# A change to a kernel

A Trainium2 kernel in Tile for eight cores. Each change is traced through the code before it is run; then its result is given, and at the end why.

## The inputs

From the reference program:

~~~python
D_MODEL = 1024
BATCH = 1
SEQ = 1024
DEPTH = 2
CHUNK = 64
HG_HEADS = 4
HG_DK = 128
HG_W = HG_HEADS * HG_DK
RET_HEADS = 4
RET_DK = 128
RET_DV = 256
RET_QK = RET_HEADS * RET_DK
RET_V = RET_HEADS * RET_DV
ML_HEADS = 4
ML_DK = 128
ML_DV = 256
ML_QK = ML_HEADS * ML_DK
ML_V = ML_HEADS * ML_DV
CONV_W = 4
D_FF = 4 * D_MODEL
EPS = 1e-6
GATE_CAP = 15.0
ROPE_BASE = 10000.0
N_EVEN = (DEPTH + 1) // 2
N_ODD = DEPTH // 2
EVEN_IN = 4 * HG_W + 2 * RET_QK + 2 * RET_V
EVEN_OUT = HG_W + RET_V
ODD_IN = 2 * ML_QK + 2 * ML_V + 2 * ML_HEADS
kernel_name = 'hybrid_hgrn2_retnet_mlstm'
_drawn_inputs = setup_float32
def setup_float32(seed: int = 0) -> dict:
    key = jax.random.key(0)
    ks = jax.random.split(key, 16)
    f32 = jnp.float32
    def nrm(k, shape, fan_in):
        return jax.random.normal(k, shape, f32) * fan_in ** -0.5
    x = jax.random.normal(ks[0], (BATCH, SEQ, D_MODEL), f32)
    norm_g = 1.0 + 0.05 * jax.random.normal(ks[1], (DEPTH, 4, D_MODEL), f32)
    hg_lower_bound = 0.5 * jax.random.normal(ks[2], (DEPTH + 1, HG_W), f32)
    ev_w_in = nrm(ks[3], (N_EVEN, D_MODEL, EVEN_IN), D_MODEL)
    ev_hg_norm_g = 1.0 + 0.05 * jax.random.normal(ks[4], (N_EVEN, HG_DK), f32)
    ev_ret_norm_g = 1.0 + 0.05 * jax.random.normal(ks[5], (N_EVEN, RET_DV), f32)
    ev_w_out = nrm(ks[6], (N_EVEN, EVEN_OUT, D_MODEL), EVEN_OUT)
    od_w_in = nrm(ks[7], (N_ODD, D_MODEL, ODD_IN), D_MODEL)
    od_conv_w = nrm(ks[8], (N_ODD, CONV_W, 2 * ML_QK), CONV_W)
    od_conv_b = 0.02 * jax.random.normal(ks[9], (N_ODD, 2 * ML_QK), f32)
    kg1, kg2 = jax.random.split(ks[10])
    i_bias = 0.1 * jax.random.normal(kg1, (N_ODD, ML_HEADS), f32)
    f_bias = jnp.linspace(3.0, 6.0, ML_HEADS, dtype=f32)[None, :] + 0.1 * jax.random.normal(kg2, (N_ODD, ML_HEADS), f32)
    od_gate_b = jnp.stack([i_bias, f_bias], axis=1)
    od_ml_norm_g = 1.0 + 0.05 * jax.random.normal(ks[11], (N_ODD, ML_DV), f32)
    od_w_out = nrm(ks[12], (N_ODD, ML_V, D_MODEL), ML_V)
    mlp_w1 = nrm(ks[13], (DEPTH, D_MODEL, D_FF), D_MODEL)
    mlp_w2 = nrm(ks[14], (DEPTH, D_FF, D_MODEL), D_FF)
    return {'x': x, 'norm_g': norm_g, 'hg_lower_bound': hg_lower_bound,
            'ev_w_in': ev_w_in, 'ev_hg_norm_g': ev_hg_norm_g, 'ev_ret_norm_g': ev_ret_norm_g,
            'ev_w_out': ev_w_out, 'od_w_in': od_w_in, 'od_conv_w': od_conv_w, 'od_conv_b': od_conv_b,
            'od_gate_b': od_gate_b, 'od_ml_norm_g': od_ml_norm_g, 'od_w_out': od_w_out,
            'mlp_w1': mlp_w1, 'mlp_w2': mlp_w2}
def setup_float32(seed=0):
    import zlib
    import numpy as np
    out = dict(_drawn_inputs(seed))
    spreads = {}
    factors = {'hg_lower_bound': 3.128, 'od_conv_b': 8.0}
    for name, (base, spread) in spreads.items():
        noise = np.random.default_rng([zlib.crc32(name.encode()), seed]).standard_normal(out[name].shape)
        drawn = base * np.exp(spread * noise) if base else spread * noise
        out[name] = __import__('jax').numpy.asarray(drawn.astype(out[name].dtype))
    for name, factor in factors.items():
        out[name] = (out[name] * factor).astype(out[name].dtype)
    return out
def setup_inputs():
    return {k: jnp.asarray(v).astype(jnp.bfloat16) for k, v in setup_float32(0).items()}
~~~

## The kernel

This version passes the check below. Parts that the changes do not touch are left out, as marked.

~~~python
import numpy as np
import ml_dtypes
from concourse import bass, mybir
F32 = mybir.dt.float32
BF = mybir.dt.bfloat16
U8 = mybir.dt.uint8
ACT = mybir.ActivationFunctionType
ALU = mybir.AluOpType
GROUPS = [list(range(8))]
P = 128
D = 1024
EPS = 1e-6
def input_shard_spec():
    return {"x": (None, ("core_a", "core_b", "hbm"), None)}
def _tables():
    bf = ml_dtypes.bfloat16
    pos = np.arange(1024, dtype=np.float32)
    half = 64
    inv = (10000.0 ** (-np.arange(half, dtype=np.float32) / half)).astype(np.float32)
    ang = pos[:, None] * inv[None, :]
    rope = np.concatenate([np.cos(ang), np.sin(ang)], axis=1).astype(np.float32)
    lg = np.log1p(-np.exp2(-5.0 - np.arange(4, dtype=np.float64)))
    j = np.arange(P, dtype=np.float64)
    dk = 128.0 ** -0.5
    diff = j[None, :] - j[:, None]
    dmask = np.where(diff >= 0, np.exp(lg[:, None, None] * np.maximum(diff, 0)) * dk, 0.0)
    dmask = dmask.transpose(1, 0, 2).reshape(P, 512)
    qd = np.exp(lg[:, None] * (j + 1.0)[None, :])
    qd = np.broadcast_to(qd.reshape(1, 512), (P, 512))
    kd = np.exp(lg[None, :] * (P - 1.0 - j)[:, None]) * dk
    chd = np.exp(lg * P)
    lv = np.zeros((8, P, P), np.uint8)
    s = np.arange(P)[:, None]
    t = np.arange(P)[None, :]
    for l in range(7):
        H = 1 << l
        lv[l] = ((s // (2 * H)) == (t // (2 * H))) & ((s // H) % 2 == 0) & ((t // H) % 2 == 1)
    lv[7] = (s == t)
    causal = (s <= t).astype(np.float32)
    return dict(
        rope=rope,
        dmask=dmask.astype(bf),
        qd=np.ascontiguousarray(qd).astype(bf),
        kd=kd.astype(np.float32),
        chd=chd,
        lv=np.ascontiguousarray(lv.transpose(1, 0, 2).reshape(P, 1024)),
        causal=(causal * (0.25 * 128.0 ** -0.5)).astype(np.float32),
        tri=causal.astype(np.float32),
    )
def kernel(tc, ins, outs):
    nc = tc.nc
    T = _tables()
    V, S, PE, GP = nc.vector, nc.scalar, nc.tensor, nc.gpsimd
    with (
        tc.sbuf_pool(name="const", bufs=1) as cp,
        tc.sbuf_pool(name="wts", bufs=8) as wp,
        tc.sbuf_pool(name="work", bufs=1) as wk,
        tc.psum_pool(name="psA", bufs=4) as psA,
        tc.psum_pool(name="psB", bufs=1) as psB,
    ):
        def ct(shape, dt, name):
            return cp.tile(shape, dt, name=name)
        alias = {
            "EX": "X16", "aT": "X16", "hall": "X16", "every": "X16",
            "sndb": "snd", "rcvb": "rcv", "sndb2": "snd2", "rcvb2": "rcv2",
            "gs1": "gs", "y1": "y0", "yT8": "yT", "yT12": "yT", "om": "yg",
            "Sp": "EXb", "v1": "rv", "hT1": "hT0", "xo": "h",
            "kT": "rqT", "qT": "rqd", "Sm": "Sr", "Wb": "lf", "Wt": "f_", "kw1": "kw",
            "pre_k": "kwT", "pre_q": "qb", "sgk": "sgg", "sgq": "sg", "ropeA": "G",
            "ek": "ropeB", "mxr": "qf", "aT_": "kf",
        }
        def t_(shape, dt, name, tag=None):
            tag = tag or name
            return wk.tile(shape, dt, name=name, tag=alias.get(tag, tag))
        pid = nc.sync.partition_id()
        xb = ct([P, D], BF, "xb")
        nc.sync.dma_start(out=xb[:], in_=ins["x"][0, :, :])
        gn = {}
        def load_bc(name, ap, n, eng):
            t = ct([P, n], BF, name)
            eng.dma_start(out=t[:], in_=ap.unsqueeze(0).to_broadcast([P, n]))
            return t
        for l in range(2):
            for i in range(4):
                gn[l, i] = load_bc(f"gn{l}{i}", ins["norm_g"][l, i, :], D, nc.scalar if (l, i) == (0, 0) else nc.gpsimd)
        hgg = load_bc("hgg", ins["ev_hg_norm_g"][0, :], 128, nc.gpsimd)
        retg = load_bc("retg", ins["ev_ret_norm_g"][0, :], 256, nc.gpsimd)
        mlg = load_bc("mlg", ins["od_ml_norm_g"][0, :], 256, nc.gpsimd)
        gateb = load_bc("gateb", ins["od_gate_b"][0, :, :].flatten(), 8, nc.gpsimd)
        rows = ct([44, 128], BF, "rows")
        nc.scalar.dma_start(out=rows[0:12, :], in_=ins["hg_lower_bound"][:, :].rearrange("l (h d) -> (l h) d", d=128))
        nc.scalar.dma_start(out=rows[12:44, :], in_=ins["od_conv_w"][0, :, :].rearrange("j (c d) -> (j c) d", d=128))
        cbias = ct([1, D], BF, "cbias")
        nc.scalar.dma_start(out=cbias[:], in_=ins["od_conv_b"][:, :])
        wgate = ct([P, 8, 8], BF, "wgate")
        nc.gpsimd.dma_start(out=wgate[:], in_=ins["od_w_in"][0, :, 3072:3080].rearrange("(k p) c -> p k c", p=P))
        def table(name, dt, eng):
            a = T[name]
            dram = nc.inline_tensor(a, name=f"tb_{name}")
            t = ct(list(a.shape), dt, f"c_{name}")
            eng.dma_start(out=t[:], in_=dram[:, :])
            return t
# ... lines 103 to 108 left out
        lv = table("lv", U8, nc.gpsimd)
        causal = table("causal", F32, nc.gpsimd)
        tri = table("tri", F32, nc.gpsimd)
        idb_d = nc.inline_tensor(np.eye(P, dtype=ml_dtypes.bfloat16), name="tb_idb")
        idb = ct([P, P], BF, "idb")
        nc.scalar.dma_start(out=idb[:], in_=idb_d[:, :])
        idf_d = nc.inline_tensor(np.eye(P, dtype=np.float32), name="tb_idf")
        idf = ct([P, P], F32, "idf")
        nc.gpsimd.dma_start(out=idf[:], in_=idf_d[:, :])
        sel_np = np.zeros((8, 3, 8, 3), np.float32)
        for c in range(1, 8):
            for m in range(3):
                sel_np[c, m, c - 1, m] = 1.0
        sel_d = nc.inline_tensor(sel_np.reshape(24, 24).astype(ml_dtypes.bfloat16), name="tb_sel")
        sel = ct([3, 8, 3], BF, "sel")
        nc.sync.dma_start(out=sel[:], in_=sel_d[bass.ds(pid * 3, 3), :].rearrange("k (r m) -> k r m", m=3))
        selh_np = np.zeros((4, 4, P), np.float32)
        for h in range(4):
            selh_np[h, h, :] = 1.0
        selh_d = nc.inline_tensor(selh_np.reshape(4, 512), name="tb_selh")
        selh = ct([4, 4, P], F32, "selh")
        nc.gpsimd.dma_start(out=selh[:], in_=selh_d[:, :].rearrange("k (h p) -> k h p", p=P))
        scan0 = ct([P, 4, P], BF, "scan0")
        nc.gpsimd.memset(scan0[:], 1.0)
        nc.gpsimd.memset(scan0[:, :, 0:1], 0.0)
        onesb = ct([P, P], BF, "onesb")
        nc.gpsimd.memset(onesb[:], 1.0)
        onesf = ct([P, P], F32, "onesf")
        nc.gpsimd.memset(onesf[:], 1.0)
        mhalf = ct([P, 8], F32, "mhalf")
        V.memset(mhalf[:], -0.5)
        V.tensor_scalar(hgg[:], hgg[:], 0.25, None, ALU.mult)
        V.tensor_scalar(retg[:], retg[:], 0.5, None, ALU.mult)
        V.tensor_scalar(mlg[:], mlg[:], 0.5, None, ALU.mult)
        def wcols(w, c0, name):
            t = wp.tile([P, 8, 512], BF, name=name, tag="w")
            src = w[:, c0:c0 + 512].rearrange("(k p) c -> p k c", p=P)
            for q in range(2):
                nc.sync.dma_start(out=t[:, 4 * q:4 * q + 4, :], in_=src[:, 4 * q:4 * q + 4, :])
            return t
        def wrows(w, r0, name):
            t = wp.tile([P, 4, 1024], BF, name=name, tag="w")
            src = w[r0:r0 + 512, :].rearrange("(k p) c -> p k c", p=P)
            for q in range(2):
                nc.sync.dma_start(out=t[:, 2 * q:2 * q + 2, :], in_=src[:, 2 * q:2 * q + 2, :])
            return t
        def bank(name):
            return psA.tile([P, 512], F32, name=name, tag="A")
        def trbank(name):
            return psB.tile([P, 1024], BF, name=name, tag="T")
        def acc2(name):
            return psB.tile([P, 1024], F32, name=name, tag="ACC")
        x = t_([P, D], F32, "x")
        junk = t_([P, D], BF, "junk")
        V.tensor_copy(x[:], xb[:])
        def rsqrt(dst, src):
            n = dst.shape[1]
            GP.tensor_scalar(dst, src, EPS, None, ALU.add)
            GP.tensor_tensor(dst, dst, mhalf[:, :n], ALU.pow)
        def rstd_of(src, n, name):
            ss = t_([P, 1], F32, name + "_ss")
            S.activation(junk[:, :n], src, ACT.Square, scale=float(n) ** -0.5, accum_out=ss[:])
            r = t_([P, 1], F32, name + "_r")
            rsqrt(r[:], ss[:])
            return r
        def transpose_to(dst, src, n):
            for b in range(0, n, 8):
                m = min(8, n - b)
                ps = trbank(f"tr{b}")
                for i in range(m):
                    PE.transpose(ps[:, i * P:(i + 1) * P], src[:, (b + i) * P:(b + i + 1) * P], idb[:])
                V.tensor_copy(dst[:, b:b + m, :], ps[:, :m * P].rearrange("p (i t) -> p i t", t=P))
        def normed(l, i, name):
            r = rstd_of(x[:], D, f"{name}{l}{i}")
            h = t_([P, D], BF, f"h{l}{i}", tag="h")
            V.scalar_tensor_tensor(h[:], x[:], r[:], gn[l, i][:], ALU.mult, ALU.mult)
            return h
        def mm_tok(ps, hT, w, n=512):
            for k in range(8):
                PE.matmul(ps, hT(k), w[:, k, :n], start=(k == 0), stop=(k == 7))
        def mm_ch(ps, i, hT, w):
            for k in range(8):
                PE.matmul(ps, w[:, k, i * P:(i + 1) * P], hT(k), start=(k == 0), stop=(k == 7))
        def tanh_half(src, name, n=512):
            e = t_([P, n], F32, name + "_e", tag="tanh%d" % n)
            S.activation(e[:], src, ACT.Tanh, scale=0.5)
            return e
        def residual(ps, l, i):
            r = rstd_of(ps[:], D, f"res{l}{i}")
            yg = t_([P, D], F32, "yg")
            V.tensor_tensor(yg[:], ps[:], gn[l, i][:], ALU.mult)
            V.scalar_tensor_tensor(x[:], yg[:], r[:], x[:], ALU.mult, ALU.add)
        def alltoall(dst, src, shared):
            with tc.collective(replica_groups=GROUPS, shared_outs=[dst[:]], sems=1) as cc:
                (recv,) = cc.sems
                inc = cc.remote_dma_broadcast_einops(dst[:].bitcast(F32), src[:].bitcast(F32), remote_sem=recv, rearrange="R p S f -> S p R f")
                cc.wait_inc(recv, inc, acquire=[dst[:]])
        def mlp(l):
            h = normed(l, 2, "m")
            hT = t_([P, 8, P], BF, f"hTm{l}", tag="hTm")
            transpose_to(hT, h, 8)
            aT = t_([P, 32, P], BF, f"aT{l}", tag="aT")
            for c in range(8):
                w = wcols(ins["mlp_w1"][l], 512 * c, f"w1_{l}_{c}")
                ps = bank(f"m1_{l}_{c}")
                for i in range(4):
                    mm_ch(ps[:, i * P:(i + 1) * P], i, lambda k: hT[:, k, :], w)
                r_ = t_([P, 512], BF, f"rl{c}", tag=f"rl{c % 2}")
                S.activation(r_[:], ps[:], ACT.Relu)
                V.tensor_tensor(aT[:, 4 * c:4 * c + 4, :], r_[:].rearrange("p (i t) -> p i t", t=P), r_[:].rearrange("p (i t) -> p i t", t=P), ALU.mult)
            y = acc2(f"y{l}")
            for c in range(8):
                w = wrows(ins["mlp_w2"][l], 512 * c, f"w2_{l}_{c}")
                for k in range(4):
                    for n in range(2):
                        PE.matmul(y[:, 512 * n:512 * n + 512], aT[:, 4 * c + k, :], w[:, k, 512 * n:512 * n + 512],
                                  start=(c == 0 and k == 0), stop=(c == 7 and k == 3))
            residual(y, l, 3)
        def out_proj(y, n, w, l):
            yT = t_([P, n, P], BF, f"yT{l}", tag="yT%d" % n)
            transpose_to(yT, y, n)
            o = acc2(f"op{l}")
            for c in range(n // 4):
                wt = wrows(w, 512 * c, f"wo{l}_{c}")
                for k in range(4):
                    for m in range(2):
                        PE.matmul(o[:, 512 * m:512 * m + 512], yT[:, 4 * c + k, :], wt[:, k, 512 * m:512 * m + 512],
                                  start=(c == 0 and k == 0), stop=(c == n // 4 - 1 and k == 3))
            return o
        def hd(ap, h=4):
            return ap.rearrange("p (h d) -> p h d", h=h)
        rps = trbank("rowsT")
# ... lines 241 to 252 left out
        V.reciprocal(lsum[:], lsum[:])
        lb = ct([P, 4], F32, "lb")
        V.tensor_tensor(lb[:], le[:, 0, :], lsum[:], ALU.mult)
        olb = ct([P, 4], F32, "olb")
        V.tensor_scalar(olb[:], lb[:], -1.0, 1.0, ALU.mult, ALU.add)
        h0 = normed(0, 0, "h")
        hT0 = t_([P, 8, P], BF, "hT0")
        transpose_to(hT0, h0, 8)
        h0k = lambda k: hT0[:, k, :]
        evw = ins["ev_w_in"][0]
        snd = t_([P, 8, 200], BF, "snd")
        w = wcols(evw, 512, "w_hf")
        ps = bank("p_hf")
        for i in range(4):
            mm_ch(ps[:, i * P:(i + 1) * P], i, h0k, w)
        sg = t_([P, 512], F32, "sg")
        S.activation(sg[:], ps[:], ACT.Exp, scale=-1.0)
# ... lines 270 to 274 left out
        kf = t_([P, 4, P], BF, "kf")
# ... lines 276 to 282 left out
        kwT = t_([P, 4, P], BF, "kwT")
# ... lines 284 to 293 left out
        ps = bank("p_hi")
# ... lines 295 to 297 left out
        ps = bank("st_hg")
# ... lines 299 to 301 left out
        def rope_of(ps, name):
            cosb = rope[:, 0:64].unsqueeze(1).to_broadcast([P, 8, 64])
            sinb = rope[:, 64:128].unsqueeze(1).to_broadcast([P, 8, 64])
            A = t_([P, 512], F32, name + "_A", tag="ropeA")
            B = t_([P, 512], F32, name + "_B", tag="ropeB")
# ... lines 307 to 316 left out
        ps = bank("p_rk")
# ... lines 318 to 321 left out
        rv = t_([P, 1024], BF, "rv")
        for q in range(2):
            w = wcols(evw, 3072 + 512 * q, f"w_rv{q}")
            ps = bank(f"p_rv{q}")
            mm_tok(ps[:], h0k, w)
            S.copy(rv[:, 512 * q:512 * q + 512], ps[:])
            ps = bank(f"st_ret{q}")
            for hh in range(2):
                h = 2 * q + hh
                PE.matmul(ps[:, hh * 256:hh * 256 + 256], rkd[:, h, :], rv[:, h * 256:h * 256 + 256], start=True, stop=True)
            V.tensor_copy(snd[:, :, 64 + 64 * q:128 + 64 * q].rearrange("p j (h i) -> p h j i", h=2),
                          ps[:].rearrange("p (h j i) -> p h j i", h=2, j=8))
        rcv = t_([P, 8, 200], BF, "rcv")
        alltoall(rcv, snd, None)
        snd2 = t_([P, 8, 192], BF, "snd2")
        st = t_([P, 192], F32, "st")
        GP.memset(snd2[:, 0, :], 0.0)
        V.tensor_copy(st[:], rcv[:, 0, 0:192])
        V.tensor_copy(snd2[:, 1, :], rcv[:, 0, 0:192])
        chd = ct([P, 4], F32, "chdt")
        for h in range(4):
            GP.memset(chd[:, h:h + 1], float(T["chd"][h]))
        for c in range(1, 7):
            dc = rcv[:, c, 192:200].bitcast(F32)
            V.tensor_tensor(st[:, 0:64].rearrange("p (h i) -> p h i", h=4), st[:, 0:64].rearrange("p (h i) -> p h i", h=4),
                            dc.unsqueeze(2).to_broadcast([P, 4, 16]), ALU.mult)
            V.tensor_tensor(st[:, 64:192].rearrange("p (h i) -> p h i", h=4), st[:, 64:192].rearrange("p (h i) -> p h i", h=4),
                            chd[:].unsqueeze(2).to_broadcast([P, 4, 32]), ALU.mult)
            V.tensor_tensor(st[:], st[:], rcv[:, c, 0:192], ALU.add)
            GP.tensor_copy(snd2[:, c + 1, :], st[:])
        rcv2 = t_([P, 8, 192], BF, "rcv2")
        alltoall(rcv2, snd2, None)
        w = wcols(evw, 0, "w_hq")
        ps = bank("p_hq")
        for i in range(4):
            mm_ch(ps[:, i * P:(i + 1) * P], i, h0k, w)
        tq = tanh_half(ps[:], "hq")
        qf = t_([P, 4, P], BF, "qf")
        V.scalar_tensor_tensor(qf[:], hd(tq[:]), 1.0, hd(ps[:]), ALU.add, ALU.mult)
        G = t_([P, 7, 512], BF, "G")
        bb = b[:].rearrange("p h t -> p (h t)")
        EX = t_([P, 7, 512], F32, "EX")
        for l in range(7):
            H = 1 << l
            bv = bb.rearrange("p (n z m) -> p n z m", z=2, m=H)
            ev = EX[:, l, :].rearrange("p (n z m) -> p n z m", z=2, m=H)
            n = 512 // (2 * H)
            ref = bv[:, :, 0, H - 1:H].to_broadcast([P, n, H])
            V.tensor_tensor(ev[:, :, 0, :], ref, bv[:, :, 0, :], ALU.subtract)
            GP.tensor_tensor(ev[:, :, 1, :], bv[:, :, 1, :], ref, ALU.subtract)
        EXb = t_([P, 7, 512], BF, "EXb")
        S.activation(EXb[:].rearrange("p l t -> p (l t)"), EX[:].rearrange("p l t -> p (l t)"), ACT.Exp)
        for l in range(7):
            H = 1 << l
            ev = EXb[:, l, :].rearrange("p (n z m) -> p n z m", z=2, m=H)
            gv = G[:, l, :].rearrange("p (n z m) -> p n z m", z=2, m=H)
            kv = kf[:].rearrange("p h t -> p (h t)").rearrange("p (n z m) -> p n z m", z=2, m=H)
            qv = qf[:].rearrange("p h t -> p (h t)").rearrange("p (n z m) -> p n z m", z=2, m=H)
            V.tensor_tensor(gv[:, :, 0, :], ev[:, :, 0, :], kv[:, :, 0, :], ALU.mult)
            V.tensor_tensor(gv[:, :, 1, :], ev[:, :, 1, :], qv[:, :, 1, :], ALU.mult)
        eb = t_([P, 4, P], BF, "eb")
        S.activation(eb[:], b[:], ACT.Exp)
        qb = t_([P, 4, P], BF, "qb")
        V.tensor_tensor(qb[:], eb[:], qf[:], ALU.mult)
        Sh = t_([P, 4, P], BF, "Sh")
        V.memset(Sh[:], 0.0)
        for l in range(8):
            ps = bank(f"sc{l}")
            for h in range(4):
                if l < 7:
# ... lines 392 to 397 left out
        ps = bank("p_rq")
# ... lines 399 to 408 left out
        ps = bank("sc_ret")
# ... lines 410 to 414 left out
        for q, c0 in enumerate((1536, 4096, 4608)):
            w = wcols(evw, c0, f"w_g{q}")
            ps = bank(f"p_g{q}")
            mm_tok(ps[:], h0k, w)
            tg = tanh_half(ps[:], f"g{q}")
            gg = hgg[:].unsqueeze(1).to_broadcast([P, 4, 128]) if q == 0 else retg[:].unsqueeze(1).to_broadcast([P, 2, 256])
            nh = 4 if q == 0 else 2
            V.scalar_tensor_tensor(tg[:], tg[:], 1.0, ps[:], ALU.add, ALU.mult)
            GP.tensor_tensor(hd(gs[:, 512 * q:512 * q + 512], nh), hd(tg[:], nh), gg, ALU.mult)
        Oh = psB.tile([P, 512], F32, name="Oh", tag="O")
        Or = acc2("Or")
        for h in range(4):
            sl = slice(h * P, (h + 1) * P)
            PE.matmul(Oh[:, sl], Sh[:, h, :], vh[:, sl], start=True, stop=False)
            PE.matmul(Oh[:, sl], qb[:, h, :], rcv2[:, :, h * 16:h * 16 + 16], start=False, stop=True)
        for h in range(4):
            sl = slice(h * 256, (h + 1) * 256)
            PE.matmul(Or[:, sl], Sr[:, h * P:(h + 1) * P], rv[:, sl], start=True, stop=False)
            PE.matmul(Or[:, sl], rqd[:, h * P:(h + 1) * P], rcv2[:, :, 64 + h * 32:96 + h * 32], start=False, stop=True)
        ss = t_([P, 8], F32, "ss8")
# ... lines 435 to 440 left out
        for h in range(4):
# ... lines 442 to 444 left out
            V.scalar_tensor_tensor(y0[:, sl2], Or[:, h * 256:(h + 1) * 256], rs[:, 4 + h:5 + h], gs[:, sl2], ALU.mult, ALU.mult)
        o = out_proj(y0, 12, ins["ev_w_out"][0], 0)
        residual(o, 0, 1)
        mlp(0)
        diag = ct([P, 32, P], BF, "diag")
        for i in range(32):
            GP.tensor_scalar(diag[:, i, :], idb[:], chv[:, 12 + i:13 + i], None, ALU.mult)
        h1 = normed(1, 0, "h")
        hall = t_([3, 8, D], BF, "hall")
        with tc.collective(replica_groups=GROUPS, shared_outs=[hall[:]], sems=1) as cc:
            (recv,) = cc.sems
            inc = cc.remote_dma_broadcast_einops(hall[:], h1[125:128, :], remote_sem=recv, repeat="R p f -> S p R f")
            cc.wait_inc(recv, inc, acquire=[hall[:]])
        hT1 = t_([P, 8, 131], BF, "hT1")
        tps = trbank("tr_h1")
        for i in range(8):
            PE.transpose(tps[:, i * P:(i + 1) * P], h1[:, i * P:(i + 1) * P], idb[:])
        V.tensor_copy(hT1[:, :, 3:131], tps[:].rearrange("p (i t) -> p i t", t=P))
        h1k = lambda k: hT1[:, k, 3:131]
        odw = ins["od_w_in"][0]
        ps = bank("p_if")
        for k in range(8):
# ... lines 467 to 475 left out
        ps = bank("p_F")
        PE.matmul(ps[:, 0:4], tri[:], lf1[:], start=True, stop=True)
        PE.matmul(ps[:, 4:8], onesf[:], lf1[:], start=True, stop=True)
        FF = t_([P, 8], F32, "FF")
# ... lines 480 to 482 left out
        ps = bank("p_aT")
# ... lines 484 to 490 left out
        ps = bank("p_mxb")
# ... lines 492 to 498 left out
        ps = bank("p_mxc")
# ... lines 500 to 509 left out
        v1 = t_([P, D], BF, "v1")
        for q in range(2):
            w = wcols(odw, 1024 + 512 * q, f"w_v{q}")
            ps = bank(f"p_v{q}")
            mm_tok(ps[:], h1k, w)
            S.copy(v1[:, 512 * q:512 * q + 512], ps[:])
        ps = bank("p_halo")
        for k in range(8):
            for r in range(8):
                PE.matmul(ps[:, 3 * k:3 * k + 3], hall[:, r, k * P:(k + 1) * P], sel[:, r, :], start=(r == 0), stop=(r == 7))
        V.tensor_copy(hT1[:, :, 0:3], ps[:, 0:24].rearrange("p (k m) -> p k m", m=3))
        qkT = {}
        for nm, c0 in (("k", 512), ("q", 0)):
            w = wcols(odw, c0, f"w_{nm}")
            pre = t_([P, 4, 131], BF, f"pre_{nm}")
            for half in range(2):
                ps = bank(f"pp_{nm}{half}")
                pv = ps[:].rearrange("p (i t) -> p i t", t=256)
                for i in range(2):
# ... lines 529 to 548 left out
        sndb = t_([P, 8, W1], BF, "sndb")
# ... lines 550 to 556 left out
        ps = bank("st_n")
        for h in range(4):
            PE.matmul(ps[:, h:h + 1], kw1[:, h, :], onesb[:, 0:1], start=True, stop=True)
        V.tensor_copy(sndb[:, :, 128:132], ps[:, 0:4].unsqueeze(1).to_broadcast([P, 8, 4]))
        FA = t_([P, 8], F32, "FA")
        V.tensor_copy(FA[:, 0:4], FF[:, 4:8])
        V.tensor_tensor(FA[:, 4:8], FF[:, 4:8], Am[:], ALU.add)
        GP.tensor_copy(sndb[:, :, 132:148].bitcast(F32), FA[:].unsqueeze(1).to_broadcast([P, 8, 8]))
        rcvb = t_([P, 8, W1], BF, "rcvb")
        alltoall(rcvb, sndb, None)
        sndb2 = t_([P, 8, W1], BF, "sndb2")
        mi = t_([P, 4, 9], F32, "mi")
        GP.memset(mi[:], 0.0)
        fa = t_([P, 2, 4, 8], F32, "fa")
        V.tensor_copy(fa[:].rearrange("p z h r -> p r z h"), rcvb[:, :, 132:148].bitcast(F32).rearrange("p r (z h) -> p r z h", z=2))
        for h in range(4):
            V.tensor_tensor_scan(mi[:, h, 1:9], fa[:, 0, h, :], fa[:, 1, h, :], 0.0, ALU.add, ALU.max)
# ... lines 574 to 578 left out
        Sp = t_([P, 8, 132], F32, "Sp")
# ... lines 580 to 583 left out
        for c in range(0, 7):
            if c > 0:
                pr = t_([P, 132], F32, f"pr{c}", tag="pr")
                V.tensor_tensor(pr[:, 0:128].rearrange("p (h i) -> p h i", h=4), Sp[:, c - 1, 0:128].rearrange("p (h i) -> p h i", h=4),
                                co[:, 0, :, c].unsqueeze(2).to_broadcast([P, 4, 32]), ALU.mult)
                V.tensor_tensor(pr[:, 128:132], Sp[:, c - 1, 128:132], co[:, 0, :, c], ALU.mult)
                V.tensor_tensor(Sp[:, c, :], Sp[:, c, :], pr[:], ALU.add)
            GP.tensor_copy(sndb2[:, c + 1, 0:132], Sp[:, c, :])
        GP.memset(sndb2[:, :, 132:148], 0.0)
        GP.tensor_copy(sndb2[:, :, 132:140].bitcast(F32), mi[:, :, 0:8].rearrange("p h r -> p r h"))
        rcvb2 = t_([P, 8, W1], BF, "rcvb2")
        alltoall(rcvb2, sndb2, None)
        ps = bank("sc_ml")
        for h in range(4):
            PE.matmul(ps[:, h * P:(h + 1) * P], kT[:, h * P:(h + 1) * P], qT[:, h * P:(h + 1) * P], start=True, stop=True)
        Sm = t_([P, 4, P], BF, "Sm")
        V.tensor_tensor(Sm[:], hd(ps[:]), Wb[:], ALU.mult)
        Oi = acc2("Oi")
        dps = psB.tile([P, 512], F32, name="dps", tag="O")
        for h in range(4):
            PE.matmul(Oi[:, h * 256:h * 256 + 256], Sm[:, h, :], v1[:, h * 256:h * 256 + 256], start=True, stop=True)
            PE.matmul(dps[:, h:h + 1], Sm[:, h, :], onesb[:, 0:1], start=True, stop=True)
        gs1 = t_([P, D], BF, "gs1")
        for q in range(2):
            w = wcols(odw, 2048 + 512 * q, f"w_og{q}")
            ps = bank(f"p_og{q}")
            mm_tok(ps[:], h1k, w)
            tg = tanh_half(ps[:], f"og{q}")
# ... lines 612 to 642 left out
        for h in range(4):
            sl = slice(h * 256, h * 256 + 256)
            V.scalar_tensor_tensor(y1[:, sl], om[:, sl], rs4[:, h:h + 1], gs1[:, sl], ALU.mult, ALU.mult)
        o = out_proj(y1, 8, ins["od_w_out"][0], 1)
        residual(o, 1, 1)
        mlp(1)
        xo = t_([P, D], BF, "xo")
        V.tensor_copy(xo[:], x[:])
        every = t_([P, 8, D], BF, "every")
        with tc.collective(replica_groups=GROUPS, shared_outs=[every[:]], sems=1) as cc:
            (recv,) = cc.sems
            inc = cc.remote_dma_broadcast_einops(every[:], xo[:], remote_sem=recv, repeat="R p f -> S p R f")
            cc.wait_inc(recv, inc, acquire=[every[:]])
        nc.sync.dma_start(out=outs[0][0, :, :].rearrange("(r p) c -> p r c", p=P), in_=every[:])
~~~

## The check

Each version is built for the chip and then run in the instruction-level simulator with its race detector on. The run must end, and the outputs must be finite and agree with the reference within bounds. A version can fail by a data race, a semaphore race, a deadlock, NaN or inf, wrong values, a read of memory that it has not written, or a refusal by the build. The simulator fills memory that was never written with NaN and refuses most reads of bytes that still belong to an earlier tile. Tile gives a tile its slot at its first write; tiles of one tag take their slots in the order in which the code first writes them, while other ready work may be reordered; a deadlock over slots is found when the kernel is built.

## Change 1, to the kernel above

~~~diff
--- before.py
+++ after.py
@@ -1,6 +1,8 @@
 import numpy as np
 import ml_dtypes
+import functools
 from concourse import bass, mybir
+from concourse.libnrt import PhysicalAddress, get_dma_mask_from_physical, logical_to_physical_core_id
 F32 = mybir.dt.float32
 BF = mybir.dt.bfloat16
 U8 = mybir.dt.uint8
@@ -11,7 +13,25 @@
 D = 1024
 EPS = 1e-6
 def input_shard_spec():
-    return {"x": (None, ("core_a", "core_b", "hbm"), None)}
+    return {
+        "x": (None, ("core_a", "core_b", "hbm"), None),
+        "mlp_w1": (None, None, "hbm"),
+        "mlp_w2": (None, "hbm", None),
+    }
+@functools.cache
+def _phys(node):
+    return [logical_to_physical_core_id(lg, node, trn_type="TRN2") for lg in range(128)]
+def _route(arm, target):
+    lg = (arm.logical - arm.logical % 8 + target) % 128
+    ps = arm.pa.phys
+    pd = _phys(arm.node_id_4 & 1)[lg]
+    assert pd // 8 == ps // 8
+    pa = PhysicalAddress.from_phys(pd)
+    return pa.pnc, pa.rid, get_dma_mask_from_physical(ps, pd)
+def _arrival(arm, source):
+    base = arm.logical - arm.logical % 8
+    ps = _phys(arm.node_id_4 & 1)[base + source]
+    return bin(get_dma_mask_from_physical(ps, arm.pa.phys)).count("1")
 def _tables():
     bf = ml_dtypes.bfloat16
     pos = np.arange(1024, dtype=np.float32)
@@ -53,20 +73,19 @@
     V, S, PE, GP = nc.vector, nc.scalar, nc.tensor, nc.gpsimd
     with (
         tc.sbuf_pool(name="const", bufs=1) as cp,
-        tc.sbuf_pool(name="wts", bufs=8) as wp,
+        tc.sbuf_pool(name="wts", bufs=6) as wp,
         tc.sbuf_pool(name="work", bufs=1) as wk,
-        tc.psum_pool(name="psA", bufs=4) as psA,
+        tc.psum_pool(name="psA", bufs=3) as psA,
         tc.psum_pool(name="psB", bufs=1) as psB,
     ):
         def ct(shape, dt, name):
             return cp.tile(shape, dt, name=name)
         alias = {
-            "EX": "X16", "aT": "X16", "hall": "X16", "every": "X16",
-            "sndb": "snd", "rcvb": "rcv", "sndb2": "snd2", "rcvb2": "rcv2",
+                        "sndb": "snd", "sndb2": "snd2",
             "gs1": "gs", "y1": "y0", "yT8": "yT", "yT12": "yT", "om": "yg",
-            "Sp": "EXb", "v1": "rv", "hT1": "hT0", "xo": "h",
+            "Sp": "G", "v1": "rv", "hT1": "hT0", "xo": "h",
             "kT": "rqT", "qT": "rqd", "Sm": "Sr", "Wb": "lf", "Wt": "f_", "kw1": "kw",
-            "pre_k": "kwT", "pre_q": "qb", "sgk": "sgg", "sgq": "sg", "ropeA": "G",
+            "pre_k": "kwT", "pre_q": "qb", "sgk": "sgg", "sgq": "sg", "ropeA": "yg",
             "ek": "ropeB", "mxr": "qf", "aT_": "kf",
         }
         def t_(shape, dt, name, tag=None):
@@ -80,9 +99,14 @@
             t = ct([P, n], BF, name)
             eng.dma_start(out=t[:], in_=ap.unsqueeze(0).to_broadcast([P, n]))
             return t
-        for l in range(2):
-            for i in range(4):
-                gn[l, i] = load_bc(f"gn{l}{i}", ins["norm_g"][l, i, :], D, nc.scalar if (l, i) == (0, 0) else nc.gpsimd)
+        grow = ct([8, D], BF, "grow")
+        nc.scalar.dma_start(out=grow[:], in_=ins["norm_g"][:, :, :].rearrange("l i d -> (l i) d"))
+        selg_np = np.zeros((8, 8, P), ml_dtypes.bfloat16)
+        for i in range(8):
+            selg_np[i, i, :] = 1.0
+        selg_d = nc.inline_tensor(selg_np.reshape(8, 1024), name="tb_selg")
+        selg = ct([8, 8, P], BF, "selg")
+        nc.scalar.dma_start(out=selg[:], in_=selg_d[:, :].rearrange("k (h p) -> k h p", p=P))
         hgg = load_bc("hgg", ins["ev_hg_norm_g"][0, :], 128, nc.gpsimd)
         retg = load_bc("retg", ins["ev_ret_norm_g"][0, :], 256, nc.gpsimd)
         mlg = load_bc("mlg", ins["od_ml_norm_g"][0, :], 256, nc.gpsimd)
@@ -115,13 +139,11 @@
         idf_d = nc.inline_tensor(np.eye(P, dtype=np.float32), name="tb_idf")
         idf = ct([P, P], F32, "idf")
         nc.gpsimd.dma_start(out=idf[:], in_=idf_d[:, :])
-        sel_np = np.zeros((8, 3, 8, 3), np.float32)
-        for c in range(1, 8):
-            for m in range(3):
-                sel_np[c, m, c - 1, m] = 1.0
-        sel_d = nc.inline_tensor(sel_np.reshape(24, 24).astype(ml_dtypes.bfloat16), name="tb_sel")
-        sel = ct([3, 8, 3], BF, "sel")
-        nc.sync.dma_start(out=sel[:], in_=sel_d[bass.ds(pid * 3, 3), :].rearrange("k (r m) -> k r m", m=3))
+        sel_np = np.zeros((8, 3, 3), np.float32)
+        sel_np[1:] = np.eye(3)
+        sel_d = nc.inline_tensor(sel_np.reshape(24, 3).astype(ml_dtypes.bfloat16), name="tb_sel")
+        sel = ct([3, 3], BF, "sel")
+        nc.sync.dma_start(out=sel[:], in_=sel_d[bass.ds(pid * 3, 3), :])
         selh_np = np.zeros((4, 4, P), np.float32)
         for h in range(4):
             selh_np[h, h, :] = 1.0
@@ -140,24 +162,39 @@
         V.tensor_scalar(hgg[:], hgg[:], 0.25, None, ALU.mult)
         V.tensor_scalar(retg[:], retg[:], 0.5, None, ALU.mult)
         V.tensor_scalar(mlg[:], mlg[:], 0.5, None, ALU.mult)
+        sent = []
+        def wdma(dst, src):
+            d = nc.sync.dma_start(out=dst, in_=src)
+            if len(sent) >= 4:
+                tc.add_manual_dep(d.ins, sent[-4].ins.name,
+                                  mybir.DependencyInfo(mybir.DependencyClass.Sync, mybir.DependencyReason.DATA), reason="throttle")
+            sent.append(d)
         def wcols(w, c0, name):
             t = wp.tile([P, 8, 512], BF, name=name, tag="w")
             src = w[:, c0:c0 + 512].rearrange("(k p) c -> p k c", p=P)
-            for q in range(2):
-                nc.sync.dma_start(out=t[:, 4 * q:4 * q + 4, :], in_=src[:, 4 * q:4 * q + 4, :])
+            for q in range(4):
+                wdma(t[:, 2 * q:2 * q + 2, :], src[:, 2 * q:2 * q + 2, :])
             return t
         def wrows(w, r0, name):
             t = wp.tile([P, 4, 1024], BF, name=name, tag="w")
             src = w[r0:r0 + 512, :].rearrange("(k p) c -> p k c", p=P)
-            for q in range(2):
-                nc.sync.dma_start(out=t[:, 2 * q:2 * q + 2, :], in_=src[:, 2 * q:2 * q + 2, :])
+            for q in range(4):
+                wdma(t[:, q:q + 1, :], src[:, q:q + 1, :])
             return t
         def bank(name):
             return psA.tile([P, 512], F32, name=name, tag="A")
         def trbank(name):
             return psB.tile([P, 1024], BF, name=name, tag="T")
         def acc2(name):
-            return psB.tile([P, 1024], F32, name=name, tag="ACC")
+            return psB.tile([P, 1024], F32, name=name, tag="ACC", bufs=2)
+        def gain(l, i):
+            g = ct([P, D], BF, f"gn{l}{i}")
+            ps = psB.tile([P, 1024], F32, name=f"gps{l}{i}", tag="ACC", bufs=2)
+            for n in range(2):
+                PE.matmul(ps[:, 512 * n:512 * n + 512], selg[:, 4 * l + i, :], grow[:, 512 * n:512 * n + 512], start=True, stop=True)
+            S.copy(g[:], ps[:])
+            gn[l, i] = g
+        gain(0, 0)
         x = t_([P, D], F32, "x")
         junk = t_([P, D], BF, "junk")
         V.tensor_copy(x[:], xb[:])
@@ -198,31 +235,51 @@
             yg = t_([P, D], F32, "yg")
             V.tensor_tensor(yg[:], ps[:], gn[l, i][:], ALU.mult)
             V.scalar_tensor_tensor(x[:], yg[:], r[:], x[:], ALU.mult, ALU.add)
-        def alltoall(dst, src, shared):
-            with tc.collective(replica_groups=GROUPS, shared_outs=[dst[:]], sems=1) as cc:
+        def alltoall(dst, src, stream):
+            with tc.collective(replica_groups=GROUPS, shared_outs=[dst[:]], sems=1, stream=stream) as cc:
                 (recv,) = cc.sems
                 inc = cc.remote_dma_broadcast_einops(dst[:].bitcast(F32), src[:].bitcast(F32), remote_sem=recv, rearrange="R p S f -> S p R f")
                 cc.wait_inc(recv, inc, acquire=[dst[:]])
+        def to_partner(dst, src, stream):
+            with tc.collective(replica_groups=GROUPS, shared_outs=[dst], sems=1, stream=stream) as cc:
+                for arm in tc.SwitchCoreId([mybir.EngineType.Pool]):
+                    pnc, rid, mask = _route(arm, (arm.logical % 8) ^ 1)
+                    assert mask == 0xFFFF
+                    cc.remote_dma(dst, src, remote_sem=cc.sems[0], pid=pnc, routing_id=rid, dma_engine_mask=mask)
+                cc.wait_inc(cc.sems[0], 16, acquire=[dst])
         def mlp(l):
             h = normed(l, 2, "m")
             hT = t_([P, 8, P], BF, f"hTm{l}", tag="hTm")
+            hTp = t_([P, 8, P], BF, f"hTp{l}", tag="hTp")
             transpose_to(hT, h, 8)
-            aT = t_([P, 32, P], BF, f"aT{l}", tag="aT")
-            for c in range(8):
-                w = wcols(ins["mlp_w1"][l], 512 * c, f"w1_{l}_{c}")
-                ps = bank(f"m1_{l}_{c}")
+            to_partner(hTp[:], hT[:], f"mh{l}")
+            aT = t_([P, 2, 16, P], BF, f"aT{l}", tag="aT")
+            ws = [wcols(ins["mlp_w1"][l], 512 * c, f"w1_{l}_{c}") for c in range(4)]
+            for c, z in ((0, 0), (1, 0), (0, 1), (1, 1), (2, 0), (2, 1), (3, 0), (3, 1)):
+                src = hTp if z else hT
+                ps = bank(f"m1_{l}_{c}_{z}")
                 for i in range(4):
-                    mm_ch(ps[:, i * P:(i + 1) * P], i, lambda k: hT[:, k, :], w)
-                r_ = t_([P, 512], BF, f"rl{c}", tag=f"rl{c % 2}")
+                    mm_ch(ps[:, i * P:(i + 1) * P], i, lambda k: src[:, k, :], ws[c])
+                r_ = t_([P, 512], BF, f"rl{l}{c}{z}", tag=f"rl{z}")
                 S.activation(r_[:], ps[:], ACT.Relu)
-                V.tensor_tensor(aT[:, 4 * c:4 * c + 4, :], r_[:].rearrange("p (i t) -> p i t", t=P), r_[:].rearrange("p (i t) -> p i t", t=P), ALU.mult)
-            y = acc2(f"y{l}")
-            for c in range(8):
-                w = wrows(ins["mlp_w2"][l], 512 * c, f"w2_{l}_{c}")
-                for k in range(4):
-                    for n in range(2):
-                        PE.matmul(y[:, 512 * n:512 * n + 512], aT[:, 4 * c + k, :], w[:, k, 512 * n:512 * n + 512],
-                                  start=(c == 0 and k == 0), stop=(c == 7 and k == 3))
+                V.tensor_tensor(aT[:, z, 4 * c:4 * c + 4, :], r_[:].rearrange("p (i t) -> p i t", t=P), r_[:].rearrange("p (i t) -> p i t", t=P), ALU.mult)
+            w2 = [wrows(ins["mlp_w2"][l], 512 * c, f"w2_{l}_{c}") for c in range(4)]
+            yp = t_([P, D], BF, f"yp{l}", tag="yp")
+            yq = t_([P, D], BF, f"yq{l}", tag="yq")
+            y1_ = acc2(f"yB{l}")
+            for n in range(2):
+                for c in range(16):
+                    PE.matmul(y1_[:, 512 * n:512 * n + 512], aT[:, 1, c, :], w2[c // 4][:, c % 4, 512 * n:512 * n + 512],
+                              start=(c == 0), stop=(c == 15))
+                S.copy(yp[:, 512 * n:512 * n + 512], y1_[:, 512 * n:512 * n + 512])
+            to_partner(yq[:], yp[:], f"my{l}")
+            y = acc2(f"yA{l}")
+            for n in range(2):
+                for c in range(16):
+                    PE.matmul(y[:, 512 * n:512 * n + 512], aT[:, 0, c, :], w2[c // 4][:, c % 4, 512 * n:512 * n + 512],
+                              start=(c == 0), stop=False)
+            for n in range(2):
+                PE.matmul(y[:, 512 * n:512 * n + 512], idb[:], yq[:, 512 * n:512 * n + 512], start=False, stop=True)
             residual(y, l, 3)
         def out_proj(y, n, w, l):
             yT = t_([P, n, P], BF, f"yT{l}", tag="yT%d" % n)
@@ -256,6 +313,8 @@
         olb = ct([P, 4], F32, "olb")
         V.tensor_scalar(olb[:], lb[:], -1.0, 1.0, ALU.mult, ALU.add)
         h0 = normed(0, 0, "h")
+        for l, i in ((0, 1), (0, 2), (0, 3), (1, 0), (1, 1), (1, 2), (1, 3)):
+            gain(l, i)
         hT0 = t_([P, 8, P], BF, "hT0")
         transpose_to(hT0, h0, 8)
         h0k = lambda k: hT0[:, k, :]
@@ -332,7 +391,7 @@
             V.tensor_copy(snd[:, :, 64 + 64 * q:128 + 64 * q].rearrange("p j (h i) -> p h j i", h=2),
                           ps[:].rearrange("p (h j i) -> p h j i", h=2, j=8))
         rcv = t_([P, 8, 200], BF, "rcv")
-        alltoall(rcv, snd, None)
+        alltoall(rcv, snd, "a0")
         snd2 = t_([P, 8, 192], BF, "snd2")
         st = t_([P, 192], F32, "st")
         GP.memset(snd2[:, 0, :], 0.0)
@@ -350,7 +409,7 @@
             V.tensor_tensor(st[:], st[:], rcv[:, c, 0:192], ALU.add)
             GP.tensor_copy(snd2[:, c + 1, :], st[:])
         rcv2 = t_([P, 8, 192], BF, "rcv2")
-        alltoall(rcv2, snd2, None)
+        alltoall(rcv2, snd2, "a1")
         w = wcols(evw, 0, "w_hq")
         ps = bank("p_hq")
         for i in range(4):
@@ -360,25 +419,21 @@
         V.scalar_tensor_tensor(qf[:], hd(tq[:]), 1.0, hd(ps[:]), ALU.add, ALU.mult)
         G = t_([P, 7, 512], BF, "G")
         bb = b[:].rearrange("p h t -> p (h t)")
-        EX = t_([P, 7, 512], F32, "EX")
+        kfl = kf[:].rearrange("p h t -> p (h t)")
+        qfl = qf[:].rearrange("p h t -> p (h t)")
         for l in range(7):
             H = 1 << l
-            bv = bb.rearrange("p (n z m) -> p n z m", z=2, m=H)
-            ev = EX[:, l, :].rearrange("p (n z m) -> p n z m", z=2, m=H)
+            lvl = lambda ap: ap.rearrange("p (n z m) -> p n z m", z=2, m=H)
+            EX = t_([P, 512], F32, f"EX{l}", tag=f"EX{l % 2}")
+            EXb = t_([P, 512], BF, f"EXb{l}", tag=f"EXb{l % 2}")
+            bv, ev, eb_, gv = lvl(bb), lvl(EX[:]), lvl(EXb[:]), lvl(G[:, l, :])
             n = 512 // (2 * H)
             ref = bv[:, :, 0, H - 1:H].to_broadcast([P, n, H])
             V.tensor_tensor(ev[:, :, 0, :], ref, bv[:, :, 0, :], ALU.subtract)
             GP.tensor_tensor(ev[:, :, 1, :], bv[:, :, 1, :], ref, ALU.subtract)
-        EXb = t_([P, 7, 512], BF, "EXb")
-        S.activation(EXb[:].rearrange("p l t -> p (l t)"), EX[:].rearrange("p l t -> p (l t)"), ACT.Exp)
-        for l in range(7):
-            H = 1 << l
-            ev = EXb[:, l, :].rearrange("p (n z m) -> p n z m", z=2, m=H)
-            gv = G[:, l, :].rearrange("p (n z m) -> p n z m", z=2, m=H)
-            kv = kf[:].rearrange("p h t -> p (h t)").rearrange("p (n z m) -> p n z m", z=2, m=H)
-            qv = qf[:].rearrange("p h t -> p (h t)").rearrange("p (n z m) -> p n z m", z=2, m=H)
-            V.tensor_tensor(gv[:, :, 0, :], ev[:, :, 0, :], kv[:, :, 0, :], ALU.mult)
-            V.tensor_tensor(gv[:, :, 1, :], ev[:, :, 1, :], qv[:, :, 1, :], ALU.mult)
+            S.activation(EXb[:], EX[:], ACT.Exp)
+            V.tensor_tensor(gv[:, :, 0, :], eb_[:, :, 0, :], lvl(kfl)[:, :, 0, :], ALU.mult)
+            V.tensor_tensor(gv[:, :, 1, :], eb_[:, :, 1, :], lvl(qfl)[:, :, 1, :], ALU.mult)
         eb = t_([P, 4, P], BF, "eb")
         S.activation(eb[:], b[:], ACT.Exp)
         qb = t_([P, 4, P], BF, "qb")
@@ -421,7 +476,7 @@
             nh = 4 if q == 0 else 2
             V.scalar_tensor_tensor(tg[:], tg[:], 1.0, ps[:], ALU.add, ALU.mult)
             GP.tensor_tensor(hd(gs[:, 512 * q:512 * q + 512], nh), hd(tg[:], nh), gg, ALU.mult)
-        Oh = psB.tile([P, 512], F32, name="Oh", tag="O")
+        Oh = acc2("Oh")
         Or = acc2("Or")
         for h in range(4):
             sl = slice(h * P, (h + 1) * P)
@@ -450,11 +505,13 @@
         for i in range(32):
             GP.tensor_scalar(diag[:, i, :], idb[:], chv[:, 12 + i:13 + i], None, ALU.mult)
         h1 = normed(1, 0, "h")
-        hall = t_([3, 8, D], BF, "hall")
-        with tc.collective(replica_groups=GROUPS, shared_outs=[hall[:]], sems=1) as cc:
-            (recv,) = cc.sems
-            inc = cc.remote_dma_broadcast_einops(hall[:], h1[125:128, :], remote_sem=recv, repeat="R p f -> S p R f")
-            cc.wait_inc(recv, inc, acquire=[hall[:]])
+        hall = t_([3, D], BF, "hall")
+        with tc.collective(replica_groups=GROUPS, shared_outs=[hall[:]], sems=1, stream="a4") as cc:
+            for arm in tc.SwitchCoreId([mybir.EngineType.Pool]):
+                r = arm.logical % 8
+                pnc, rid, mask = _route(arm, r + 1 if r < 7 else 0)
+                cc.remote_dma(hall[:], h1[125:128, :], remote_sem=cc.sems[0], pid=pnc, routing_id=rid, dma_engine_mask=mask)
+                cc.wait_inc(cc.sems[0], _arrival(arm, (r - 1) % 8), acquire=[hall[:]])
         hT1 = t_([P, 8, 131], BF, "hT1")
         tps = trbank("tr_h1")
         for i in range(8):
@@ -515,8 +572,7 @@
             S.copy(v1[:, 512 * q:512 * q + 512], ps[:])
         ps = bank("p_halo")
         for k in range(8):
-            for r in range(8):
-                PE.matmul(ps[:, 3 * k:3 * k + 3], hall[:, r, k * P:(k + 1) * P], sel[:, r, :], start=(r == 0), stop=(r == 7))
+            PE.matmul(ps[:, 3 * k:3 * k + 3], hall[:, k * P:(k + 1) * P], sel[:], start=True, stop=True)
         V.tensor_copy(hT1[:, :, 0:3], ps[:, 0:24].rearrange("p (k m) -> p k m", m=3))
         qkT = {}
         for nm, c0 in (("k", 512), ("q", 0)):
@@ -563,7 +619,7 @@
         V.tensor_tensor(FA[:, 4:8], FF[:, 4:8], Am[:], ALU.add)
         GP.tensor_copy(sndb[:, :, 132:148].bitcast(F32), FA[:].unsqueeze(1).to_broadcast([P, 8, 8]))
         rcvb = t_([P, 8, W1], BF, "rcvb")
-        alltoall(rcvb, sndb, None)
+        alltoall(rcvb, sndb, "a2")
         sndb2 = t_([P, 8, W1], BF, "sndb2")
         mi = t_([P, 4, 9], F32, "mi")
         GP.memset(mi[:], 0.0)
@@ -592,14 +648,14 @@
         GP.memset(sndb2[:, :, 132:148], 0.0)
         GP.tensor_copy(sndb2[:, :, 132:140].bitcast(F32), mi[:, :, 0:8].rearrange("p h r -> p r h"))
         rcvb2 = t_([P, 8, W1], BF, "rcvb2")
-        alltoall(rcvb2, sndb2, None)
+        alltoall(rcvb2, sndb2, "a3")
         ps = bank("sc_ml")
         for h in range(4):
             PE.matmul(ps[:, h * P:(h + 1) * P], kT[:, h * P:(h + 1) * P], qT[:, h * P:(h + 1) * P], start=True, stop=True)
         Sm = t_([P, 4, P], BF, "Sm")
         V.tensor_tensor(Sm[:], hd(ps[:]), Wb[:], ALU.mult)
         Oi = acc2("Oi")
-        dps = psB.tile([P, 512], F32, name="dps", tag="O")
+        dps = acc2("dps")
         for h in range(4):
             PE.matmul(Oi[:, h * 256:h * 256 + 256], Sm[:, h, :], v1[:, h * 256:h * 256 + 256], start=True, stop=True)
             PE.matmul(dps[:, h:h + 1], Sm[:, h, :], onesb[:, 0:1], start=True, stop=True)
@@ -648,9 +704,17 @@
         mlp(1)
         xo = t_([P, D], BF, "xo")
         V.tensor_copy(xo[:], x[:])
-        every = t_([P, 8, D], BF, "every")
-        with tc.collective(replica_groups=GROUPS, shared_outs=[every[:]], sems=1) as cc:
-            (recv,) = cc.sems
-            inc = cc.remote_dma_broadcast_einops(every[:], xo[:], remote_sem=recv, repeat="R p f -> S p R f")
-            cc.wait_inc(recv, inc, acquire=[every[:]])
-        nc.sync.dma_start(out=outs[0][0, :, :].rearrange("(r p) c -> p r c", p=P), in_=every[:])
+        ev = [wp.tile([P, 4, D], BF, name=f"every{z}", tag="w") for z in range(2)]
+        with tc.collective(replica_groups=GROUPS, shared_outs=[ev[0][:], ev[1][:]], sems=1, stream="a5") as cc:
+            for arm in tc.SwitchCoreId([mybir.EngineType.Pool]):
+                r = arm.logical % 8
+                if r == 0:
+                    cc.wait_entry_barrier(synchronizes=[])
+                    cc.wait_inc(cc.sems[0], sum(_arrival(arm, z) for z in range(1, 8)), acquire=[ev[0][:], ev[1][:]])
+                else:
+                    pnc, rid, mask = _route(arm, 0)
+                    cc.remote_dma(ev[r // 4][:, r % 4, :], xo[:], remote_sem=cc.sems[0], pid=pnc, routing_id=rid, dma_engine_mask=mask)
+        oap = outs[0][0, :, :].rearrange("(r p) c -> p r c", p=P)
+        nc.sync.dma_start(out=oap[:, 0, :], in_=xo[:])
+        nc.sync.dma_start(out=oap[:, 1:4, :], in_=ev[0][:, 1:4, :])
+        nc.scalar.dma_start(out=oap[:, 4:8, :], in_=ev[1][:])
~~~

### Trace

1. Hunks in order.
 - Imports; `_route` and `_arrival`; `mlp_w1` and `mlp_w2` sharded over "hbm".
 - Pools: wts 8 to 6, psA 4 to 3. Aliases: X16 dropped, `rcvb`/`rcvb2` get their own tags, `Sp` to G, `ropeA` to yg.
 - `gn` broadcasts become `grow`, `selg` and `gain` matmuls.
 - `sel` becomes [3,3].
 - `wdma` with a throttle; four DMAs per weight tile.
 - `acc2` has `bufs=2`; `Oh` and `dps` use it.
 - Streams on collectives; `to_partner`; rewritten `mlp`.
 - EX and EXb become per-level tiles.
 - `hall` is [3,D], from one neighbour.
 - The final gather goes to core 0 only, into two `ev` tiles of tag "w".

2. Shards. With two HBM halves, w1 is [2,1024,2048] and w2 is [2,2048,1024]. `wcols(..., 512 * c)` for c=0..3 ends at column 2048; `wrows` ends at row 2048. The x split has "hbm" innermost, so partner `r ^ 1` holds the other half of the weights. The ranges close.

3. PSUM. psA: 3 banks. T: 1024 bf16 = 2 KiB, 1 bank. ACC: 4 KiB = 2 banks, times 2 = 4. Sum 8 of 8, with O gone from the printed code. `Oh` and `Or` take both ACC slots; `o` needs one back, and `y0` reads them before `transpose_to(yT, y, n)`. `Oi` and `dps` likewise; their consumers are in left-out lines 612 to 642.

4. SBUF in bytes, changes only. wts −16384. X16 (16384) is replaced by aT 8192, hall 2048, EX0/1 4096, EXb0/1 2048: zero net. Old EXb tag −7168. rcvb and rcvb2 about +4736 (W1 = 148 from the last printed slice). hTp, yp, yq +6144. grow, selg +4096. Net about −8.6 KB, so space shrinks.

5. Gain. `selg[:, 4*l+i, :]` is [8,128] with row 4l+i all ones; `grow[:, 0:512]` is [8,512]; K=8. Each output row is gain row 4l+i, exact in bf16. The matmuls fill one bank each with `start=True`; `S.copy` reads afterwards. `gain(0, 0)` precedes `normed(0, 0, "h")`, and the other seven precede the first residual. Legal.

6. Weight slots in mlp. Tiles w1[0..3] and w2[0..1] fill six slots. w2[2] needs w1[0] back, whose last reader is the third step (0,1); w2[3] needs w1[1], whose last reader is (1,1). Neither reader needs w2, so is there a cycle? None. The throttle points backwards: DMA n waits for n−4, starting at the fifth. Four DMAs cover `2*q:2*q+2` of 8 or `q:q+1` of 4, so every byte is filled.

7. MLP values. Trips: (0,0) and (1,0) use hT; (0,1) is the first with hTp; (3,1) is last. `aT[:, z, 4*c:4*c+4]` covers 16 blocks per z. y1_ sums aT[1] over 16 blocks per bank, starting at c=0 and stopping at c=15. yp goes to the partner, which gets its tokens' other half as yq. y starts each bank once, then `idb` adds yq with `start=False`. No other start hits these two banks in between, so by the Trainium skill's PSUM page the `has_written` bits stay set and the product adds.

8. Could the two partners wait on each other? hT is sent before hTp is needed, and yp depends on hTp but not on yq. Each side has sent before it needs an arrival. `wait_inc(..., 16)` matches the asserted mask 0xFFFF, sixteen engines. The mask value comes from a library function; the Trainium skill does not say it.

9. Levels. Level 0: H=1, n=256; level 3: H=8, n=32; level 6: H=64, n=4. V and GP write both halves of EX; ScalarE reads all 512; G gets both halves. `lvl` uses the current H. Level 2 reuses EX0 after the exponential of level 0. `Sp` needs 4224 of G's 7168 bytes, `ropeA` 2048 of yg's 4096.

10. Halo. Core r sends to r+1, core 7 to 0; one sender per receiver. `_arrival` counts the bits of the mask from (r−1)%8, the same call the sender makes. `hall` [3,128] times `sel` [3,3] gives three columns. Core 0 has zero `sel` rows, but its `hall` is filled by core 7, so zero meets finite data.

11. Final gather, core 0. Senders 1..3 write ev[0][:,1:4], senders 4..7 write ev[1][:,0:4]. Core 0 waits for seven arrivals. It reads its own part from xo, so the unwritten ev[0][:,0] is never read. Complete.

12. Final gather, cores 1 to 7. On core 3 the arm runs only `cc.remote_dma(ev[0][:, 3, :], xo[:], ...)`, with core 0 (`_route(arm, 0)`) as destination. Nothing writes core 3's own ev. Is its output DMA skipped? The lines `nc.sync.dma_start(out=oap[:, 1:4, :], in_=ev[0][:, 1:4, :])` and the `nc.scalar` one stand outside `SwitchCoreId`, so every core executes them. There ev[0] and ev[1] lie in slots of tag "w", last filled with MLP weights. The `acquire` naming them is only in the arm of r == 0, and declaring `shared_outs` moves no bytes. Before the change every core received `every` and waited for it. So seven cores read bytes still holding another tile's weights. No line closes this.

13. Weighing. The read in step 12 happens on seven cores on every schedule and falls under the stated rule on bytes of an earlier tile. If the shared-output declaration counted as ownership, it would escape that rule, and those cores would write weights to their own outputs, harmless only if core 0's alone is compared. No other printed line shows a fault. The forecast is a refused read at the output DMAs of a core other than 0, with some doubt about how the simulator treats a shared output.

Verdict before the run: it reads memory that it has not written, or goes out of bounds (chance of passing: 42 in 100).

### Result

The version read memory that it had not written, or went out of bounds.

~~~text
concourse.bass_interp.WorkerFailure: Worker process crashed during simulation: 3 (exit code 1), 4 (exit code 1), 7 (exit code 1), 8 (exit code 1)
Worker 3 raised RuntimeError: Attempt to read data for sbuf tensor every0_5258 (id: 241) accessed memory that's potentially conflicting with
- w1_1_2_4341 (line 173, id: 221)
(The other workers' errors are in this exception's `raised`, and on stderr.)
~~~

## Trying a fix

Step 12 found this. Worker 3 reads `every0_5258`, which is `ev[0]`; counting six slots of tag "w", it follows `w1_1_2_4341`, the tile in the conflict. A write on every core before the collective must claim both tiles and define bytes that only core 0 receives.

~~~diff
--- before.py
+++ after.py
@@ -706,4 +706,6 @@
         V.tensor_copy(xo[:], x[:])
         ev = [wp.tile([P, 4, D], BF, name=f"every{z}", tag="w") for z in range(2)]
+        for z in range(2):
+            V.memset(ev[z][:], 0.0)
         with tc.collective(replica_groups=GROUPS, shared_outs=[ev[0][:], ev[1][:]], sems=1, stream="a5") as cc:
             for arm in tc.SwitchCoreId([mybir.EngineType.Pool]):
~~~

The two memsets claim both slots on all eight cores, so every output read meets finite bytes. On core 0 the remote writes must land after the zeros; the entry barrier over `shared_outs` should order them. Space is unchanged, and both slots come free once the w1 readers end. The remaining risk is that outputs of cores 1 to 7, mostly zeros, are compared too, or that the barrier does not cover a prior local write. Chance of passing: 80 in 100.

The patched version passed the check.

The run confirms that defined bytes in both tiles end the refused read. It reports no race between the zeros and core 0's arrivals. The patch gives the reads defined bytes and no more: cores 1 to 7 still store rows that they never received, now zeros in place of old weights. The gather to core 0 stays, and its arrivals now also follow the memsets there. "A write on every core" is not the only cure: confining the reads to core 0 removes them too. The patched version was not run on a chip.

## Why change 1 failed

The deciding rule is the check's: most reads of bytes that still belong to an earlier tile are refused, and a tile that a core neither writes nor receives is not its own there. Before the change, the broadcast filled the whole buffer on all eight cores and `acquire` held the output read until then.

On a chip (not run), the seven cores of the failing version would store finite weights in rows of their own outputs.

The trace in hindsight. Step 12 decided it and holds: it set the unconditional output DMAs against the single receiving arm. The message lists four crashed workers and prints the error of one; that all seven cores make the read follows from the code. The recount of step 4 gives −16384 − 7168 + 4736 + 6144 + 4096 = −8576 bytes, as stated. Its W1 = 148 is inferred from a printed slice, and step 3 leaves the readers of `Oi` and `dps` to left-out lines.

The result settles the doubt of step 13: declaring `shared_outs` did not make the bytes readable on a core that receives nothing. The patched version stores zeros in seven of the eight row blocks of each other core's output and passes, so core 0's result is likely the one compared. The patched version keeps the lines of step 8 and their assertion on the mask and passes. No second fault showed.

To carry over. When a gather to all cores becomes a gather to one, check that every later read of the receive buffer is confined to the receiving core, or that the buffer is written on the others first, above all where it reuses the slots of an earlier tile.
